# A change to a kernel

A Trainium2 kernel in Tile. Each change is traced through the code before it is run; then its result is given, and at the end why.

## The inputs

From the reference program:

~~~python
D_MODEL = 1024
BATCH = 1
SEQ = 2048
DEPTH = 2
CHUNK = 64
N_META = 16
Q_BLOCK = 128
HEAD_DIM = 64
SB_HEADS = 8
MLA_HEADS = 8
MLA_NOPE = 64
MLA_ROPE = 32
MLA_V = 64
MLA_Q_RANK = 256
MLA_KV_RANK = 256
ROPE_BASE = 10000.0
SWA_HEADS = 8
SWA_KV_HEADS = 2
WINDOW = 128
WINDOW_CHUNKS = WINDOW // CHUNK
BAND_BACK = WINDOW + CHUNK
FOX_HEADS = 8
FORGET_BIAS_INIT = 3.0
A_WIDTH = SB_HEADS * HEAD_DIM
B_WIDTH = MLA_HEADS * MLA_V
C_WIDTH = SWA_HEADS * HEAD_DIM
C_KV_WIDTH = SWA_KV_HEADS * HEAD_DIM
D_WIDTH = FOX_HEADS * HEAD_DIM
EVEN_WIDTH = A_WIDTH + B_WIDTH
ODD_WIDTH = C_WIDTH + D_WIDTH
EVEN_IN = 3 * A_WIDTH + MLA_Q_RANK + MLA_KV_RANK + MLA_ROPE + EVEN_WIDTH
ODD_IN = C_WIDTH + 2 * C_KV_WIDTH + 3 * D_WIDTH + FOX_HEADS + ODD_WIDTH
N_EVEN = (DEPTH + 1) // 2
N_ODD = DEPTH // 2
DN_ALPHA = (2 * DEPTH) ** 0.25
DN_BETA = (8 * DEPTH) ** -0.25
LN_EPS = 1e-5
RMS_EPS = 1e-6
NEG = -1e30
kernel_name = 'hybrid_chunk_causal_sb_mla_swa_fox'
def setup_inputs(seed: int = 0) -> dict:
    key = jax.random.key(seed)
    ks = jax.random.split(key, 15)
    nrm = lambda k, shape, scale: jax.random.normal(k, shape, jnp.float32) * scale
    return {
        'x': nrm(ks[0], (BATCH, SEQ, D_MODEL), 1.0),
        'meta_tokens': nrm(ks[1], (N_META, D_MODEL), 1.0),
        'w_in_even': nrm(ks[2], (N_EVEN, D_MODEL, EVEN_IN), D_MODEL ** -0.5),
        'g_cq': 1.0 + nrm(ks[3], (N_EVEN, MLA_Q_RANK), 0.02),
        'g_ckv': 1.0 + nrm(ks[4], (N_EVEN, MLA_KV_RANK), 0.02),
        'w_uq': nrm(ks[5], (N_EVEN, MLA_Q_RANK, MLA_HEADS * (MLA_NOPE + MLA_ROPE)), MLA_Q_RANK ** -0.5),
        'w_ukv': nrm(ks[6], (N_EVEN, MLA_KV_RANK, MLA_HEADS * (MLA_NOPE + MLA_V)), MLA_KV_RANK ** -0.5),
        'w_out_even': nrm(ks[7], (N_EVEN, EVEN_WIDTH, D_MODEL), DN_BETA * EVEN_WIDTH ** -0.5),
        'w_in_odd': nrm(ks[8], (N_ODD, D_MODEL, ODD_IN), D_MODEL ** -0.5),
        'b_forget': FORGET_BIAS_INIT + nrm(ks[9], (N_ODD, FOX_HEADS), 0.1),
        'sink_logits': nrm(ks[10], (N_ODD, SWA_HEADS), 0.5),
        'w_out_odd': nrm(ks[11], (N_ODD, ODD_WIDTH, D_MODEL), DN_BETA * ODD_WIDTH ** -0.5),
        'ln_gain': 1.0 + nrm(ks[12], (DEPTH, D_MODEL), 0.02),
        'ln_bias': nrm(ks[13], (DEPTH, D_MODEL), 0.02),
    }
def setup_inputs(seed=0):
    import zlib
    import numpy as np
    out = dict(_drawn_inputs(seed))
    spreads = {}
    factors = {'meta_tokens': 8.0,
     'g_cq': 8.0,
     'g_ckv': 8.0,
     'w_uq': 4.824,
     'w_ukv': 4.195,
     'b_forget': 64.0,
     'sink_logits': 24.509}
    for name, (base, spread) in spreads.items():
        noise = np.random.default_rng([zlib.crc32(name.encode()), seed]).standard_normal(out[name].shape)
        drawn = base * np.exp(spread * noise) if base else spread * noise
        out[name] = __import__('jax').numpy.asarray(drawn.astype(out[name].dtype))
    for name, factor in factors.items():
        out[name] = (out[name] * factor).astype(out[name].dtype)
    return out
~~~

## The kernel

This version passes the check below. Parts that the changes do not touch are left out, as marked.

~~~python
import heapq
from collections import deque
from contextlib import ExitStack
import numpy as np
import concourse.bass as bass
import concourse.tile as tile
from concourse import mybir
from concourse.bass_isa import ReduceOp
from concourse.masks import make_identity
F32 = mybir.dt.float32
F16 = mybir.dt.float16
BF16 = mybir.dt.bfloat16
# ... lines 13 to 17 left out
D = 1024
SEQ = 2048
META = 16
NT = SEQ + META
NTILE = SEQ // 128
NBLK = 4
NPAIR = 4
HD = 64
ROPE = 32
ALPHA = 4.0 ** 0.25
LN_EPS = 1e-5
RMS_EPS = 1e-6
TINY = 2.0 ** -20
# ... lines 31 to 37 stand in the diff
    return c0, (528 if t == 0 else 512)
# ... lines 39 to 66 left out
    def inv(self, s, mul=1.0):
        nc = self.nc
        r = self.scratch()
        nc.vector.tensor_scalar(
            r.bitcast(I32), s.bitcast(I32), -1.0, float(254 * 2 ** 23), ALU.mult, ALU.add
        )
        return self.scal(r, mul)
# ... lines 74 to 77 left out
    def scal(self, a, c):
        o = self.col()
        self.nc.vector.tensor_scalar(o, a, c, None, ALU.mult)
        return o
# ... lines 82 to 85 left out
class Flow:
# ... lines 87 to 90 left out
        self.load = dict.fromkeys("ADGS", 0.0)
# ... lines 92 to 99 stand in the diff
            self.kick(e)
    def kick(self, e):
        if self.q[e] and self.busy[e] <= self.t:
            _, _, ns, fn, then, lat = heapq.heappop(self.q[e])
            self.busy[e] = self.t + ns
            fn()
            def end():
# ... lines 107 to 112 left out
        end = self.t + ns
# ... lines 114 to 145 left out
    def get(self, fn, k=1):
        self.q.append((k, fn))
        self.pump()
    def free(self, k=1):
        self.used -= k
        self.pump()
# ... lines 152 to 158 left out
def act(n, ap=False, sb=False):
    return 0.834 * n + 50.0 + (93.0 if ap else 0.0) + (42.0 if sb else 0.0)
def dve(n):
# ... lines 162 to 167 stand in the diff
    with ExitStack() as ctx, tc.manual_schedule():
        K = Kern(tc, io, ctx)
        K.run(stop)
class Kern:
    def __init__(self, tc, io, ctx):
        self.tc, self.nc, self.io, self.ctx = tc, tc.nc, io, ctx
# ... lines 174 to 176 left out
        self.small = self.pool(ctx, "small", 8)
        self.ps = ctx.enter_context(tc.tile_pool(name="ps", bufs=2, space=PSUM))
        self.p2 = Pow2(nc, self.const, self.small)
# ... lines 180 to 186 left out
        self.half = c.tile([128, 1], F32, name="half")
# ... lines 188 to 193 stand in the diff
    def masks(self):
        nc = self.nc
        self.mask = {}
        for i, n in enumerate(("sb", "fox", "mla")):
            st = self.small.tile([128, 128], F32, name=f"mst{i}", tag="mst", bufs=1)
# ... lines 199 to 202 left out
    def pool(self, es, name, bufs=1, side="left"):
        return es.enter_context(self.tc.tile_pool(name=name, bufs=bufs, side=side, reuse_waits="tile"))
# ... lines 205 to 287 left out
        for ns in gen:
# ... lines 289 to 296 left out
    def poll(self, cond, fn, every=300.0):
        if cond():
            fn()
        else:
            self.f.at(every, lambda: self.poll(cond, fn, every))
    def psP(self):
        return self.ps.tile([128, 512], F32, name="psP", tag="P", bufs=2)
    def psS(self):
        return self.ps.tile([128, 512], F32, name="psS", tag="S", bufs=4)
    def psO(self):
        return self.ps.tile([128, 128], F32, name="psO", tag="O", bufs=2)
    def dma(self, out, in_, then=None, lat=DLAT, pr=None, eng=None):
        self.f.job("S", DMA, lambda: self.nc.sync.dma_start(out=out, in_=in_), then, pr, lat)
    def adma(self, out, in_, then=None, lat=DLAT, pr=None):
        self.f.job("A", 180.0, lambda: self.nc.scalar.dma_start(out=out, in_=in_), then, pr, lat)
    def pdma(self, out, in_, then=None, lat=DLAT, pr=None):
        self.f.job("G", 1050.0, lambda: self.nc.gpsimd.dma_start(out=out, in_=in_), then, pr, lat)
    def allreduce(self, m, then, pr=None):
        r = self.small.tile([128, 1], F32, name="amr", tag="amr")
        self.f.job("G", 400.0, lambda: self.nc.gpsimd.partition_all_reduce(r, m, 128, ReduceOp.absmax), lambda: then(r), pr)
    def absmax(self, out, src, axis, n, then, pr=None):
        self.f.job("D", dve(n), lambda: self.nc.vector.tensor_reduce(out, src, axis=axis, op=ALU.max, apply_absolute_value=True), then, pr)
    def split(self, src, s, hi, lo, n, then=None, pr=None):
# ... lines 320 to 322 left out
            lambda: f.job("D", dve(n), lambda: nc.vector.scalar_tensor_tensor(lo, src, s, hi, ALU.mult, ALU.subtract), then, pr), pr,
# ... lines 324 to 338 left out
            def fn():
                for j, st in enumerate(g.st):
                    nc.vector.tensor_reduce(mm[:, j:j + 1], st[:, :, :g.width], axis=AX.XY, op=ALU.max, apply_absolute_value=True)
                if k > 1:
                    nc.vector.tensor_reduce(mm[:, 0:1], mm[:, :k], axis=AX.X, op=ALU.max)
            f.job("D", k * dve(8 * g.width), fn, lambda: self.allreduce(mm[:, 0:1], lambda r: scale(g, r), f.t + LATE), f.t + LATE)
        def scale(g, r):
            def fn():
                g.s = self.p2.from_max(r)
            f.job("D", 250.0, fn, lambda: spl(g), f.t + LATE)
# ... lines 349 to 362 left out
    def group(self, src, width=128, norm=False):
        g = Bag()
        g.src = src if isinstance(src, list) else [src]
        g.width, g.norm, g.ready, g.nready = width, norm, False, False
        return g
    def maxnorm(self, parts, g, after=None):
        nc, f = self.nc, self.f
        mx = self.small.tile([128, 24], F32, name="nmx", tag="nmx", bufs=3)
# ... lines 371 to 378 left out
                e, ns, eng = "G", gps(k * n), nc.gpsimd
# ... lines 380 to 382 left out
            def fn():
                for kt in range(k):
                    nc.tensor.matmul(ps[:, :n], lhsT=self.ones, rhs=sq[:, kt, :n], start=kt == 0, stop=kt == k - 1)
# ... lines 386 to 392 left out
                    f.job("D", 100.0, lambda: nc.vector.tensor_reduce(mx[:, 23:24], mx[:, :len(parts)], axis=AX.X, op=ALU.max), root)
            f.job("D", dve(n), lambda: nc.vector.tensor_reduce(mx[:, i:i + 1], ps[:, :n], axis=AX.X, op=ALU.max), end)
        r = self.small.tile([128, 1], F32, name="nr", tag="nr")
        def root():
            f.job("G", 150.0, lambda: nc.gpsimd.tensor_tensor(r, mx[:, 23:24], self.half, ALU.pow), fin)
        def fin():
            def fn():
                g.nb = self.p2.mul(r, self.p2.inv(g.s), 1.02)
                g.nready = True
                if after:
                    after()
# ... lines 404 to 416 left out
    def mm3(self, out, kts, st, mv, n, cut=6):
# ... lines 418 to 426 left out
    def proj_T(self, wt, kts, col, mv, t, emit, width=128):
        for o, n in self.halves(t):
            yield from self.bank()
            ps = self.psP()
            hold = self.hold()
            yield from self.mm3(
                ps[:width, :n], kts, lambda kt, x: wt[x][:, kt, col:col + width],
                lambda kt, x: mv(x)[:, kt, o:o + n], n,
            )
            def end(hold=hold):
# ... lines 437 to 443 stand in the diff
        nc = self.nc
# ... lines 445 to 447 left out
        ps = self.psP()
        hold = self.hold()
# ... lines 450 to 468 left out
        yield acc
# ... lines 470 to 476 stand in the diff
        sc = lambda x: scale[64 * x:64 * x + 64] if ap else scale
        def emit(ps, o, n, end):
            pr = f.t - EARLY
            left = [2]
            hold = self.hold()
# ... lines 482 to 504 left out
    def late(self, blk, fn):
        b, self.blk = self.blk, blk
        fn()
        self.blk = b
    def q_block(self, wt, kts, col, mv, t, scale=QS):
# ... lines 510 to 513 left out
    def k_block(self, wt, kts, col, mv, t, scale=QS):
# ... lines 515 to 523 left out
        src = ps[:r, 0:128].rearrange("p (a b) -> p a b", b=64)
# ... lines 525 to 531 left out
        pr.V[u] = v
# ... lines 533 to 538 left out
    def vm_tile(self, pr):
# ... lines 540 to 542 left out
        def go():
            pr.VM = vm
            for j in range(8):
# ... lines 546 to 563 stand in the diff
            return [(SEQ, 0, True)]
# ... lines 565 to 582 left out
    def qk(self, ps, hd, u, spans, Q, KV, mask=None):
# ... lines 584 to 586 left out
        ns = 0.0
        first = True
# ... lines 589 to 603 left out
        end = c + w + (META if meta else 0)
# ... lines 605 to 615 left out
        e.it, e.pcol, e.hd, e.ch, e.first, e.last, e.done = it, pcol, hd, ch, first, last, done
# ... lines 617 to 620 left out
        e.pr = self.f.t
# ... lines 622 to 639 left out
        e.P, e.ready = P, True
# ... lines 641 to 645 left out
        p, it = e.p, e.it
# ... lines 647 to 651 left out
        p.nb = 2 * p.nt + (1 if p.hb else 0)
# ... lines 653 to 664 left out
                self.shl.get(lambda: self.pv_tile(p, self.hl.tile([128, 1152], F16, name="hl", tag="hl")))
# ... lines 666 to 679 left out
        for fn in p.wait:
# ... lines 681 to 683 left out
        it.hm = self.hl.tile([128, 1152], F16, name="hm", tag="hm", bufs=2)
        q, it.hmq = it.hmq, []
        for fn in q:
            fn()
    def pv_hi(self, e):
        nc, f, it, p = self.nc, self.f, e.it, e.p
# ... lines 690 to 704 left out
            def fn():
                if e.nt:
                    eng.tensor_tensor(t[:r, a + w:a + 2 * w], e.P[:r, e.pcol:e.pcol + w], t[:r, a:a + w], ALU.subtract)
                if e.meta:
                    eng.tensor_tensor(mb[:, :, 2 + e.hd, :], src, mb[:, :, e.hd, :], ALU.subtract)
# ... lines 710 to 719 left out
    def pv_tr(self, p):
        r = p.it.r
        p.p = self.pt.tile([128, 9, 128], F16, name="pt", tag="pt")
        p.ready = False
        self.mulq.append(p)
        def tr():
            self.nc.sync.dma_start_transpose(out=p.p[:, :p.nb, :r], in_=p.t[:r, :128 * p.nb])
        def got():
# ... lines 728 to 735 stand in the diff
            if it.po is None:
                if self.sO.full():
                    if not self.omul:
                        self.omul = True
                        self.sO.get(self.got_o)
# ... lines 741 to 751 left out
        nc, it, p, r = self.nc, x.it, x.p, x.it.r
# ... lines 753 to 768 left out
        it = Bag()
        it.u, it.r, it.pr = u, tile_cols(u)[1], pr
        it.po, it.hm, it.hmq, it.pack, it.lastpack = None, None, [], None, None
        it.t0 = self.f.t
        it.bias = self.lobias
# ... lines 774 to 779 left out
            f.job("G", gps(128), lambda: nc.gpsimd.tensor_tensor(t[:r, 1, :], m[:r], t[:r, 0, :], ALU.subtract),
                  lambda: f.at(SLACK, lambda: self.dma(self.io["mx"][c:c + r, pair], t[:r], done)))
        f.job("A", act(128, sb=True), lambda: nc.scalar.copy(t[:r, 0, :], m[:r]), lo)
    def sb_item(self, pr, u, done):
# ... lines 784 to 786 left out
        it = self.new_item(pr, u)
# ... lines 788 to 791 left out
            def fn():
                nc.vector.scalar_tensor_tensor(m[:r], it.po[:r], pr.fm[:r], pr.G[u][:r], ALU.mult, ALU.mult)
# ... lines 794 to 799 left out
        it.mix = mix
        for hd in range(2):
            prev = [None]
            left = [2] * (len(chs) - 1) + [1]
            def read(i, left=left):
                left[i] -= 1
                if not left[i]:
                    self.spc.free()
            for i, ch in enumerate(chs):
                n = ch[1] + (META if ch[2] else 0)
                while self.sS.full():
                    yield None
                self.sS.take()
# ... lines 813 to 819 stand in the diff
        r, pr = it.r, it.pr
# ... lines 821 to 823 left out
        def sig1():
            nc.scalar.activation(b[:r, 1:n + 1], ps[:r, :n], AF.Sigmoid, scale=pr.scn[:r])
# ... lines 826 to 841 left out
                f.job("D", dve(n), lambda: nc.vector.tensor_tensor(pc[:r, :n], ps[:r, :n], pc[:r, :n], ALU.mult), mulled, e.pr)
# ... lines 843 to 848 left out
    def sm_item(self, pr, u, mask, done):
        nc, f = self.nc, self.f
        while pr.VM is None:
# ... lines 852 to 858 stand in the diff
            while self.srow.full():
                yield None
            self.srow.take()
            row = self.rows.tile([128, NT], F32, name="srow", tag="srow")
            mx = self.small.tile([128, 8], F32, name="smx", tag="smx")
# ... lines 864 to 872 left out
            for i, ch in enumerate(chs):
# ... lines 874 to 880 left out
                def evac(ps=ps, n=n, o=o, j=j, sp=sp, row=row, mx=mx, hd=hd):
# ... lines 882 to 885 left out
                    else:
                        for x, (kb, ko, w, oo) in enumerate(sp):
                            nc.vector.tensor_tensor_reduce(
                                row[:r, o + oo:o + oo + w], ps[:r, oo:oo + w], pr.cum[kb][hd][:r, ko:ko + w],
                                1.0, -3e38, ALU.add, ALU.max, mx[:r, j + x:j + x + 1],
                            )
                def after(soft=soft):
                    self.sS.free()
                    soft.left -= 1
# ... lines 895 to 901 stand in the diff
                yield ns
    def sm_soft(self, it, hd, row, n, mx, nmx, es):
        nc, f, r = self.nc, self.f, it.r
        sc, nsc = it.pr.sc, it.pr.nsc
        pr = es[0].pr
        st = self.small.tile([128, 8], F32, name="smt", tag="smt")
        def fn():
            m = mx[:r, 0:1]
            if nmx > 1:
                nc.vector.tensor_reduce(st[:r, 0:1], mx[:r, :nmx], axis=AX.X, op=ALU.max)
# ... lines 912 to 937 stand in the diff
            def done():
# ... lines 939 to 944 left out
    def need(self, kb, qb):
        def fn(m):
            if m >= 16:
                return -1
            k = 4 * ((m - kb) // 4) + 3 if m >= kb else -1
            return max(k, m - qb)
        return fn
    def work_pools(self, es, tag, hl=3, pt=4, kp=5, vp=22, qp=2, gp=9):
        P = lambda n, b: self.pool(es, n + tag, b)
        self.hl = P("hl", hl)
        self.pt = P("pt", pt)
        self.mx = P("mx", 3)
        self.sg = P("sg", 2)
        self.kp = P("kp", kp)
        self.vp = P("vp", vp)
        self.qp = P("qp", qp)
        self.gp = P("gp", gp)
        self.shl, self.spt, self.shm = Slots(hl), Slots(pt), Slots(2)
    def load_x(self, es):
        nc, f, io = self.nc, self.f, self.io
        xp = self.pool(es, "xst", 1)
        st = [xp.tile([128, 8, blk_cols(t)[1]], F32, name=f"xst{t}") for t in range(NBLK)]
        mx = self.small.tile([128, 8], F32, name="xmx", tag="xmx", bufs=1)
# ... lines 968 to 976 left out
        def scale(r):
            def fn():
                self.sx = self.xn.s = self.p2.from_max(r)
            f.job("D", 250.0, fn, lambda: [spl(t) for t in range(NBLK)])
# ... lines 981 to 1001 left out
    def phase_sb(self):
        nc, io, f = self.nc, self.io, self.f
        es = ExitStack()
        hp = self.pool(es, "hT0", 1, "right")
        self.hT = [[hp.tile([128, 8, blk_cols(t)[1]], F16, name=f"h0_{x}_{t}") for t in range(NBLK)] for x in range(2)]
# ... lines 1007 to 1027 left out
        self.spc = Slots(3)
        def units(pr):
            g = pr.g
            def fn():
                pr.ug = self.p2.mul(self.sx, g["g"].s, QS)
                pr.uv = self.p2.mul(self.sx, g["v"].s, QS)
                pr.ugm = self.p2.mul(self.sx, g["m"].s, QS)
                pr.isg = self.p2.inv(pr.ug, QS)
                pr.isgm = self.p2.inv(pr.ugm, QS)
                self.ugm[pr.i] = pr.ugm
# ... lines 1038 to 1045 left out
            def fn():
                iqk = self.p2.inv(self.p2.mul(g["q"].s, g["k"].s))
                isx2 = self.p2.inv(self.p2.mul(self.sx, self.sx))
                pr.scp = self.p2.mul(iqk, isx2, 2.0 ** 50 * HD ** -0.5)
                pr.scn = self.p2.scal(pr.scp, -1.0)
# ... lines 1051 to 1099 left out
        A, P = [], []
# ... lines 1101 to 1119 left out
        nc, io, f = self.nc, self.io, self.f
# ... lines 1121 to 1134 left out
            def scale(r):
                def fn():
                    g.s = self.p2.from_max(r)
                f.job("D", 250.0, fn, spl)
# ... lines 1139 to 1151 left out
        p2, s = self.p2, [g.s for g in self.mg]
# ... lines 1153 to 1160 left out
    def cq_block(self, t, cqg, krg):
        nc, io, f = self.nc, self.io, self.f
        def tail(ps, pk, u, end):
# ... lines 1164 to 1192 left out
            def los():
                nc.vector.tensor_tensor(hl[:r, 512:1024], cn[:r, :512], hl[:r, 0:512], ALU.subtract)
                nc.vector.tensor_tensor(kb[:, :, 1, :], src, kb[:, :, 0, :], ALU.subtract)
            def tr():
                pt = self.pt.tile([128, 9, 128], F16, name="cpt", tag="pt")
                def got():
                    self.shl.free()
# ... lines 1200 to 1206 stand in the diff
            s3 = lambda: f.job("G", 300.0, root, s4, p)
# ... lines 1208 to 1216 left out
        def gen():
# ... lines 1218 to 1229 left out
            for u in self.tiles_of(t):
# ... lines 1231 to 1236 left out
                yield from self.proj_tok(
                    [(krg.w[0], 0, 64)], u, self.hmv(t), range(8),
                    lambda pk, end, u=u, box=box: tail(box[0][0], pk, u, lambda: [box[0][1](), end()]),
                )
            if t == 3:
                self.swst.free()
        return gen
# ... lines 1244 to 1250 stand in the diff
        qrp = self.pool(es, "qrp", 1)
        rp = self.pool(es, "rope", 1)
        k2p = self.pool(es, "k2p", 1)
        k2, kr3 = {}, {}
        for t in range(NBLK):
            c0, wd = blk_cols(t)
            kr3[t] = k2p.tile([128, wd], F16, name=f"kr3{t}")
            for r0 in (0, 64):
                self.dma(kr3[t][r0:r0 + 32, :], io["krT"][32:64, c0:c0 + wd])
            for y in range(2 if t == 0 else 1):
                a, b = k2[t, y] = [k2p.tile([128, wd], F16, name=f"k2{n}{t}{y}") for n in "ab"]
                for dst in (a[64:96], a[96:128], b[0:32], b[32:64]):
                    self.dma(dst, io["krT"][0:32, c0:c0 + wd])
        self.lobias = 0.0
# ... lines 1265 to 1267 left out
        for p in range(NPAIR):
            pr = Bag()
            pr.i = 4 + p
            pr.V, pr.G, pr.Q, pr.KV, pr.cum = {}, {}, {}, {}, None
            pr.VM = None
            pr.sc, pr.nsc = self.msc, self.mnsc
            pr.n = Bag()
            pr.n.s, pr.n.nready = self.mg[1].s, False
            pairs.append(pr)
# ... lines 1277 to 1283 stand in the diff
                f.at(80000, lambda: self.poll(lambda: self.wog.s is not None, lambda: self.wo_split(0)))
        for p, pr in enumerate(pairs):
            pr.fgready = False
# ... lines 1287 to 1312 left out
                f.job("G", 1200.0, lambda: nc.gpsimd.tensor_tensor(rq[0][:, :wd], rq[0][:, :wd], rq[1][:, :wd], ALU.add),
                      lambda: f.job("A", act(wd, sb=True), lambda: nc.scalar.copy(qr[t][0][:, :wd], rq[0][:, :wd]), lo))
            def lo():
                f.job("D", dve(wd), lambda: nc.vector.tensor_tensor(qr[t][1][:, :wd], rq[0][:, :wd], qr[t][0][:, :wd], ALU.subtract),
                      lambda: [fin(), hold()])
# ... lines 1318 to 1324 left out
                    f.job("D", dve(n), lambda: nc.vector.scalar_tensor_tensor(
                        rq[x][:, o:o + n], ps[:, :n], 2.0 ** -24, tb[x][:, o:o + n], ALU.mult, ALU.mult), got, f.t - EARLY)
                yield from self.proj_T(self.wq, kts, 512 + 256 * x + 64 * p, lambda y: cq[y][:, 0:2, :], t, ev)
        def pblock(p, t):
            pr = pairs[p]
            c0, wd = blk_cols(t)
            def gen():
# ... lines 1332 to 1334 left out
                load_cq(m + 1)
# ... lines 1336 to 1350 stand in the diff
                k2a, k2b = k2[(t, p % 2) if t == 0 else (t, 0)]
                yield from self.heads(
                    self.wk, kts, 128 * p, lambda y: cq[y][:, 2:4, :], t, self.fk,
                    (ka[0:64], kb[64:128]), (k2a[0:64], k2b[64:128]), ((ka[64:128], ka[0:64]), (kb[0:64], kb[64:128])),
                )
                pr.KV[t] = (ka, kb, None, k2a, k2b, kr3[t])
                qa, qb, q2a, q2b = [self.qp.tile([128, 528], F16, name=n, tag=n) for n in ("qa", "qb", "q2a", "q2b")]
                hold2 = self.hold()
                def q2r():
                    r0 = 64 * (p % 2)
                    def fn():
                        for x in range(2):
                            nc.vector.tensor_copy(q2a[64 + 32 * x:96 + 32 * x, :wd], qr[t][x][r0:r0 + 32, :wd])
                            nc.vector.tensor_copy(q2b[32 * x:32 + 32 * x, :wd], qr[t][x][r0 + 32:r0 + 64, :wd])
# ... lines 1365 to 1374 left out
                for u in self.tiles_of(t):
                    yield from self.proj_tok(
                        [(self.wk, 512 + 128 * p, 128)], u, lambda y: cq[y][:, 2:4, :], kts,
                        lambda ps, end, u=u: self.v_evac(ps, u, pr, end),
                    )
            return gen
        A, P = [], []
        for p in range(NPAIR):
            pr = pairs[p]
            for t in range(NBLK):
                A.append(self.ablock(
# ... lines 1386 to 1392 stand in the diff
        nc, io, f = self.nc, self.io, self.f
# ... lines 1394 to 1396 left out
        def one(kt):
            st = self.wst.tile([128, 8, 128], F32, name="wst", tag="wst").rearrange("p a b -> p (a b)")
            m = self.small.tile([128, 1], F32, name="amx", tag="amx")
            def scale(r):
                self.swst.free()
                def fn():
                    so[kt] = self.p2.from_max(r)
                    if len(so) == 8:
                        g.s = so
                f.job("D", 250.0, fn)
# ... lines 1407 to 1410 left out
        nc, io, f = self.nc, self.io, self.f
        g = self.wog
        sc = {}
# ... lines 1414 to 1434 left out
    def phase_out(self, layer):
        nc, io, f = self.nc, self.io, self.f
# ... lines 1437 to 1463 left out
        def load(i):
            c, r = tile_cols(tiles[i])
            xt = lp.tile([128, 1024], F32, name="xres", tag="xres")
            b = ld[i] = Bag()
            b.xt, b.ready = xt, 0
# ... lines 1469 to 1479 stand in the diff
            c, r = tile_cols(u)
            yield from self.until(lambda: i in ld and ld[i].ready == 2)
            mt, xt = ld[i].mt, ld[i].xt
            st = self.small.tile([128, 16], F32, name="bst", tag="bst")
            def half(ps, hf):
                sl = slice(512 * hf, 512 * hf + 512)
                def fn():
                    nc.vector.scalar_tensor_tensor(xt[:r, sl], ps[:r], g.iU[:r], xt[:r, sl], ALU.mult, ALU.add)
                    nc.vector.bn_stats(st[:r, 6 * hf:6 * hf + 6], xt[:r, sl])
                def after():
                    self.sP.free()
                    if hf == 1:
                        f.job("D", 250.0, stats, lambda: f.job("G", 150.0, root, norm))
                f.job("D", 2 * dve(520), fn, after)
# ... lines 1494 to 1506 left out
            def done(y):
# ... lines 1508 to 1512 left out
                hl = lp.tile([128, 2, 1024], F16, name="hhl", tag="hhl", bufs=2)
                t = tile_block(u)
# ... lines 1515 to 1527 stand in the diff
        self.stream(self.until(lambda: g.ready))
# ... lines 1529 to 1574 left out
    def phase_fox(self):
# ... lines 1576 to 1594 left out
        def units(pr):
            g = pr.g
# ... lines 1597 to 1606 stand in the diff
            def fn():
                pr.uqk = self.p2.mul(self.p2.mul(self.sh, g["q"].s, QS), self.p2.mul(self.sh, g["k"].s, QS), HD ** 0.5)
                pr.sc = self.p2.inv(pr.uqk)
                pr.nsc = self.p2.scal(pr.sc, -1.0)
            f.job("D", 400.0, fn, None, f.t - EARLY)
        def cums(pr, p, t):
            c0, wd = blk_cols(t)
            pr.cum[t] = []
            for hd in range(2):
# ... lines 1616 to 1622 stand in the diff
            pr = pairs[p]
            def gen():
# ... lines 1625 to 1635 left out
                for u in self.tiles_of(t):
                    def ev(ps, end, u=u):
                        r = tile_cols(u)[1]
                        if u == 16:
                            self.v_evac(ps, u, pr, end)
                            return
                        left = [2]
                        def half():
                            left[0] -= 1
# ... lines 1645 to 1651 stand in the diff
                    qk_units(pr)
                hold = self.hold()
                self.poll(lambda: self.cumready, lambda b=self.blk: self.late(b, lambda: [cums(pr, p, t), hold()]))
# ... lines 1655 to 1660 left out
        A, P = [], []
# ... lines 1662 to 1671 left out
    def phase_swa(self):
# ... lines 1673 to 1698 left out
        def units(pr):
            p, g = pr.p, pr.g
            bias = [bp.tile([128, 512], F32, name=f"bias{hd}", tag=f"bias{hd}") for hd in range(2)]
            def fn():
                pr.uqk = self.p2.mul(self.p2.mul(self.sh, g["q"].s, QS), self.p2.mul(self.sh, gk.s, QS), HD ** 0.5)
                pr.sc = self.p2.inv(pr.uqk)
# ... lines 1705 to 1714 stand in the diff
                    x = self.p2.scal(pr.uqk, 2.0 ** -(heads[hd] + 1))
                    nc.vector.scalar_tensor_tensor(bias[hd], tab[0], x, tab[1], ALU.mult, ALU.add)
                    pr.snk.append(self.p2.mul(sink[:, heads[hd]:heads[hd] + 1], pr.uqk))
            f.job("D", 2600.0, fn, lambda: self.poll(lambda: self.wog.s is not None, lambda: self.wo_split(1)) if p == 3 else None, f.t - EARLY)
        def pblock(p, t):
            pr = pairs[p]
            def gen():
# ... lines 1722 to 1733 left out
                yield from self.q_block(g["q"].w[0], range(8), 0, self.hmv(t), t)
# ... lines 1735 to 1741 stand in the diff
        for p in range(NPAIR):
            pr = pairs[p]
            for t in range(NBLK):
                A.append(self.ablock(self.tiles_of(t, False), lambda u, d, pr=pr: self.swa_item(pr, u, KV, sh, d)))
                P.append(pblock(p, t))
# ... lines 1747 to 1749 left out
    def swa_item(self, pr, u, KV, sh, done):
        nc, f = self.nc, self.f
        t = tile_block(u)
        nw = 256 if u < 15 else 128
# ... lines 1754 to 1760 stand in the diff
            kt = tile_block(u + i)
# ... lines 1762 to 1766 left out
        def head(hd, ps):
            row = self.rows.tile([128, 273], F32, name="wrow", tag="wrow")
            st = self.small.tile([128, 8], F32, name="smx", tag="smx")
            def sc():
                nc.vector.tensor_tensor_reduce(row[:, 0:nw], ps[:, 0:nw], pr.bias[hd][:, 0:nw], 1.0, -3e38, ALU.add, ALU.max, st[:, 0:1])
                mbias = pr.bias[hd][:, 256 + META * (15 - u):256 + META * (16 - u)]
                nc.vector.tensor_tensor_reduce(row[:, nw:n], ps[:, nw:n], mbias, 1.0, -3e38, ALU.add, ALU.max, st[:, 1:2])
                nc.vector.tensor_copy(row[:, n:n + 1], pr.snk[hd])
                nc.vector.tensor_copy(st[:, 2:3], pr.snk[hd])
# ... lines 1776 to 1790 stand in the diff
            def lo():
                d, g = dve(nw + 60), gps(nw + 60)
                eng, name, ns = (nc.vector, "D", d) if f.load["D"] + d < f.load["G"] + g else (nc.gpsimd, "G", g)
                def fn():
                    eng.tensor_tensor(hl[:, o + nw:o + 2 * nw], row[:, :nw], hl[:, o:o + nw], ALU.subtract)
                    eng.tensor_tensor(mb[:, :, 2 + hd, :], src, mb[:, :, hd, :], ALU.subtract)
                f.job(name, ns, fn, after, pri)
            def after():
                self.srow.free()
                left[0] -= 1
                if not left[0]:
                    self.spt.get(tr)
            f.job("A", act(nw, sb=True) + 80, hi, lo, pri)
# ... lines 1804 to 1810 stand in the diff
            def fn():
                for hd in range(2):
                    out = it.po[:, 64 * hd:64 * hd + 64]
                    for i in range(nt):
                        vt = sh.V[u + i]
                        a, b = 2 * nt * hd + i, 2 * nt * hd + nt + i
                        nc.tensor.matmul(out, lhsT=p[:, a, :], rhs=vt[:, hd, 0, :], start=i == 0 and hd == 0, stop=False)
                        nc.tensor.matmul(out, lhsT=p[:, a, :], rhs=vt[:, hd, 1, :], start=False, stop=False)
                        nc.tensor.matmul(out, lhsT=p[:, b, :], rhs=vt[:, hd, 0, :], start=False, stop=False)
                nc.tensor.matmul(it.po, lhsT=p[:, nb - 1, :], rhs=sh.VM, start=False, stop=True)
# ... lines 1821 to 1824 left out
        it.hl = self.hl.tile([128, 1152], F16, name="hl", tag="hl")
        for hd in range(2):
            while self.sS.full() or self.srow.full():
                yield None
            self.sS.take()
# ... lines 1830 to 1836 stand in the diff
    x = np.concatenate([f("meta_tokens"), f("x")[0]], 0)[::-1]
    A = {"xr": x}
# ... lines 1839 to 1916 left out
def kernel(**inputs):
# ... lines 1918 to 1920 left out
    A = _host(inputs)
# ... lines 1922 to 1932 left out
~~~

## The check

Each version is built for the chip and then run in the instruction-level simulator with its race detector on. The run must end, and the outputs must be finite and agree with the reference within bounds. A version can fail by a data race, a semaphore race, a deadlock, NaN or inf, wrong values, a read of memory that it has not written, or a refusal by the build. The simulator fills memory that was never written with NaN and refuses most reads of bytes that still belong to an earlier tile. Tile gives a tile its slot at its first write; tiles of one tag take their slots in the order in which the code first writes them, while other ready work may be reordered; a deadlock over slots is found when the kernel is built.

## Change 1, to the kernel above

~~~diff
--- before.py
+++ after.py
@@ -31,7 +31,8 @@
 BIG = 2.0 ** 100
 E15 = 2.0 ** 15
 QS = 2.0 ** -25
-LAT, DMA, DMAT, DLAT = 70.0, 650.0, 1240.0, 1700.0
+LAT = {"P": 190.0, "A": 145.0, "D": 140.0, "G": 65.0, "S": 0.0}
+DMA, DLAT = 560.0, 1850.0
 EARLY, LATE, XLOAD, SLACK = 3000.0, 20000.0, 4000.0, 1500.0
 def blk_cols(t):
     c0 = SEQ - 512 * (t + 1)
@@ -92,8 +93,9 @@
     def at(self, lag, fn):
         self.n += 1
         heapq.heappush(self.ev, (self.t + lag, self.n, fn))
-    def job(self, e, ns, fn, then=None, pr=None, lat=LAT):
+    def job(self, e, ns, fn, then=None, pr=None, lat=None):
         self.n += 1
+        lat = LAT[e] if lat is None else lat
         heapq.heappush(self.q[e], (self.t if pr is None else pr, self.n, ns, fn, then, lat))
         if e != "P":
             self.load[e] += ns
@@ -162,6 +164,8 @@
     return 1.042 * n + 69.0
 def gps(n):
     return 2.25 * n + 75.0
+def tr_ns(nb):
+    return 1230.0 if nb < 8 else 1300.0 if nb == 8 else 1410.0
 class Bag:
     pass
 def body(tc, io, stop=None):
@@ -188,6 +192,8 @@
         nc.vector.memset(self.half, 0.5)
         self.mhalf = c.tile([128, 1], F32, name="mhalf")
         nc.vector.memset(self.mhalf, -0.5)
+        self.alpha = c.tile([128, 1], F32, name="alpha")
+        nc.vector.memset(self.alpha, ALPHA)
         self.um = [None] * 8
         self.sS, self.sP, self.sO = Slots(4), Slots(2), Slots(2)
         self.pvq, self.trq, self.mulq = deque(), deque(), deque()
@@ -437,7 +443,7 @@
                 self.sP.free()
                 hold()
             blk = self.blk
-            self.f.at(LAT, lambda ps=ps, o=o, n=n, end=end: self.late(blk, lambda: emit(ps, o, n, end)))
+            self.f.at(LAT["P"], lambda ps=ps, o=o, n=n, end=end: self.late(blk, lambda: emit(ps, o, n, end)))
     def hmv(self, t):
         return lambda x: self.hT[x][t]
     def proj_tok(self, groups, u, mv, kts, emit, cut=12):
@@ -470,7 +476,7 @@
         def end():
             self.sP.free()
             hold()
-        self.f.at(LAT, lambda: emit(ps, end))
+        self.f.at(LAT["P"], lambda: emit(ps, end))
     def heads(self, wt, kts, col, mv, t, scale, his, los, extra=()):
         nc, f = self.nc, self.f
         ap = not isinstance(scale, float)
@@ -546,18 +552,16 @@
                 hd, part = j % 2, j // 4
                 self.adma(vm[16 * j:16 * j + 16, 64 * hd:64 * hd + 64], v[:META, hd, part, :], pr=f.t - EARLY)
         f.job("G", 200.0, lambda: nc.gpsimd.memset(vm, 0.0), go, f.t - EARLY)
-    def gate_exp(self, ps, r, col, isg, fq, out, end, first=None):
+    def gate(self, ps, r, col, hsg, end):
         nc, f = self.nc, self.f
         e = self.sg.tile([128, 256], F32, name="ge", tag="sg")
         g = self.gp.tile([128, 128], F32, name="g", tag="g")
         src = ps[:r, col:col + 128]
         p = f.t - EARLY
         def fn():
-            nc.vector.tensor_scalar(e[:r, :128], e[:r, :128], 1.0, 3e38, ALU.add, ALU.min)
-            nc.vector.reciprocal(e[:r, :128], e[:r, :128])
-            nc.vector.scalar_tensor_tensor(g[:r], src, fq[:r], e[:r, :128], ALU.mult, ALU.mult)
-        f.job("A", act(128, True), lambda: nc.scalar.activation(e[:r, :128], src, AF.Exp, scale=isg[:r]),
-              lambda: f.job("D", 3 * dve(110), fn, end, p), p)
+            nc.vector.scalar_tensor_tensor(g[:r], e[:r, :128], 1.0, src, ALU.add, ALU.mult)
+        f.job("A", act(128, True), lambda: nc.scalar.activation(e[:r, :128], src, AF.Tanh, scale=hsg[:r]),
+              lambda: f.job("D", dve(128), fn, end, p), p)
         return g
     def chunks(self, u):
         if u == 16:
@@ -728,8 +732,7 @@
             (self.shm if p.hb else self.shl).free()
             p.ready = True
             self.pump_mul()
-        ns = DMAT if p.nb > 2 else 700.0
-        self.f.job("S", ns, tr, got, p.pr, DLAT)
+        self.f.job("S", tr_ns(p.nb), tr, got, p.pr, DLAT)
     def pump_mul(self):
         while self.mulq and self.mulq[0].ready:
             it = self.mulq[0].it
@@ -813,7 +816,7 @@
                 ps = self.psS()
                 ns = self.qk(ps, hd, u, self.spans(ch), pr.Q[tile_block(u)], pr.KV, (self.mask["sb"], 128) if i == 0 else None)
                 e = self.pv(it, 0, hd, ch, i == 0, i == len(chs) - 1, None)
-                self.f.at(ns + LAT, lambda ps=ps, n=n, e=e, i=i, prev=prev, read=read: self.spc.get(lambda: self.sb_sig(ps, n, e, i, prev, read)))
+                self.f.at(ns + LAT["P"], lambda ps=ps, n=n, e=e, i=i, prev=prev, read=read: self.spc.get(lambda: self.sb_sig(ps, n, e, i, prev, read)))
                 yield ns
     def sb_sig(self, ps, n, e, i, prev, read):
         nc, f, it = self.nc, self.f, e.it
@@ -852,7 +855,8 @@
             yield None
         it = self.new_item(pr, u)
         r = it.r
-        it.rs = [None, None]
+        it.st = self.small.tile([128, 4], F32, name="ist", tag="ist")
+        it.sums = 2
         it.mix = lambda: self.sm_mix(it, pr, u, done)
         chs = self.chunks(u)
         for hd in range(2):
@@ -895,7 +899,7 @@
                     if not soft.left:
                         self.sm_soft(it, *soft.args)
                 es.append(self.pv(it, o, hd, ch, i == 0, i == len(chs) - 1, read))
-                f.at(ns + LAT, lambda n=n, evac=evac, after=after, e=es[-1], sp=sp: f.job("D", dve(n) + 70.0 * len(sp) - 10, evac, after, e.pr))
+                f.at(ns + LAT["P"], lambda n=n, evac=evac, after=after, e=es[-1], sp=sp: f.job("D", dve(n) + 70.0 * len(sp) - 10, evac, after, e.pr))
                 j += 1 if pr.cum is None else len(sp)
                 o += n
                 soft.args = (hd, row, o, mx, j, es)
@@ -912,26 +916,34 @@
                 m = st[:r, 0:1]
             nc.vector.tensor_scalar(st[:r, 1:2], m, nsc[:r], 10.0, ALU.mult, ALU.add)
         def ex():
-            nc.scalar.activation(row[:r, :n], row[:r, :n], AF.Exp, bias=st[:r, 1:2], scale=sc[:r], accum_out=st[:r, 2:3])
+            nc.scalar.activation(row[:r, :n], row[:r, :n], AF.Exp, bias=st[:r, 1:2], scale=sc[:r], accum_out=it.st[:r, hd:hd + 1])
         def after():
-            it.rs[hd] = st[:, 3:4]
-            f.job("D", 130.0, lambda: nc.vector.reciprocal(st[:r, 3:4], st[:r, 2:3]), None, pr)
+            self.sm_sum(it, pr)
             for e in es:
                 self.pv_ready(e, row)
         f.job("D", 200.0, fn, lambda: f.job("A", act(n, True, True) + 180, ex, after, pr), pr)
+    def sm_sum(self, it, pr):
+        nc, r = self.nc, it.r
+        it.sums -= 1
+        if it.sums:
+            return
+        def fn():
+            nc.vector.reciprocal(it.st[:r, 2:4], it.st[:r, 0:2])
+            nc.vector.tensor_scalar(it.st[:r, 2:4], it.st[:r, 2:4], it.pr.fq[:r], None, ALU.mult)
+        self.f.job("D", 270.0, fn, None, pr)
     def sm_mix(self, it, pr, u, done):
         nc, f, r = self.nc, self.f, it.r
         m = self.mx.tile([128, 128], F32, name="mixed", tag="mixed")
         def fn():
             for hd in range(2):
                 sl = slice(64 * hd, 64 * hd + 64)
-                nc.vector.scalar_tensor_tensor(m[:r, sl], it.po[:r, sl], it.rs[hd][:r], pr.G[u][:r, sl], ALU.mult, ALU.mult)
+                nc.vector.scalar_tensor_tensor(m[:r, sl], it.po[:r, sl], it.st[:r, 2 + hd:3 + hd], pr.G[u][:r, sl], ALU.mult, ALU.mult)
         def after():
             self.sO.free()
             self.store_mixed(m, u, pr.i, None)
             if done:
                 done()
-        f.job("D", 2 * dve(64), fn, after, it.t0)
+        f.job("D", 360.0, fn, after, it.t0)
     def ablock(self, tiles, item):
         def gen(n):
             left = [len(tiles)]
@@ -1200,7 +1212,7 @@
                     for x in range(2):
                         self.dma(io["cqT"][x][:, :, c:c + r], pt[:, 4 * x:4 * x + 4, :r])
                     self.dma(io["krT"][:, c:c + r], pt[:64, 8, :r], self.spt.free)
-                f.job("S", DMAT, lambda: nc.sync.dma_start_transpose(out=pt[:, :, :r], in_=hl[:r, :]), got, p, DLAT)
+                f.job("S", tr_ns(9), lambda: nc.sync.dma_start_transpose(out=pt[:, :, :r], in_=hl[:r, :]), got, p, DLAT)
             s6 = lambda: f.job("D", dve(512) + dve(64), los, lambda: self.spt.get(tr), p)
             s5 = lambda: f.job("A", act(600, sb=True), his, s6, p)
             s4 = lambda: f.job("D", 2 * dve(310), norm, lambda: [end(), s5()], p)
@@ -1244,7 +1256,7 @@
     def phase_mla(self):
         nc, io, f = self.nc, self.io, self.f
         es = ExitStack()
-        self.work_pools(es, "m", gp=2)
+        self.work_pools(es, "m", gp=2, qp=3, kp=6)
         self.rows = self.pool(es, "rowm", 3)
         self.srow = Slots(3)
         cqp = self.pool(es, "cqp", 2)
@@ -1277,7 +1289,7 @@
         def unit(p, pr):
             bv = self.p2.scal(pr.n.nb, 16.0)
             self.um[4 + p], fm = self.mix_units(bv, self.bgm[p], self.muv, self.ugm[p])
-            pr.fg = self.p2.scal(fm, E15)
+            pr.fq = self.p2.scal(fm, E15)
             pr.fgready = True
             if p == 3:
                 f.at(30000, lambda: self.wo_absmax(0))
@@ -1336,15 +1348,11 @@
                 g = self.gp.tile([128, 4, 128], F32, name="gl4", tag="gl4")
                 gm = self.gp.tile([16, 128], F32, name="glm", tag="glm", bufs=1) if t == 0 else None
                 hold = self.hold()
-                def scale():
-                    f.job("G", gps(512), lambda: nc.gpsimd.tensor_scalar(g, g, pr.fg, None, ALU.mult), hold)
-                    if gm is not None:
-                        f.job("G", gps(128), lambda: nc.gpsimd.tensor_scalar(gm, gm, pr.fg[:16], None, ALU.mult))
                 if t == 0:
                     self.dma(gm, io["gm"][p, SEQ:NT, :])
                     pr.G[16] = gm
                 self.dma(g, io["gm"][p, c0:c0 + 512, :].rearrange("(a b) d -> b a d", b=128),
-                         lambda: self.poll(lambda: pr.fgready, scale))
+                         lambda: self.poll(lambda: pr.fgready, hold))
                 for i in range(4):
                     pr.G[15 - 4 * t - i] = g[:, 3 - i, :]
                 ka, kb = [self.kp.tile([128, 528], F16, name=n, tag=n) for n in ("ka", "kb")]
@@ -1386,7 +1394,7 @@
                     self.tiles_of(t), lambda u, d, pr=pr: self.sm_item(pr, u, None if u == 16 else (self.mask["mla"], 64), d),
                 ))
                 P.append(pblock(p, t))
-        self.drive(A, P, self.need(5, 2))
+        self.drive(A, P, self.need(6, 3))
         f.flush()
         es.close()
     def wo_absmax(self, layer):
@@ -1469,11 +1477,11 @@
             def got():
                 b.ready += 1
             def scale():
-                f.job("G", 1200.0, lambda: nc.gpsimd.tensor_scalar(xt[:r], xt[:r], ALPHA, None, ALU.mult), got)
+                f.job("G", gps(1024), lambda: nc.gpsimd.tensor_tensor(xt[:r], xt[:r], self.alpha[:r].to_broadcast([r, 1024]), ALU.mult), got)
             self.dma(xt[:r], io["xr" if layer == 0 else "h1"][c:c + r, :], scale, 3000.0)
             def loadm():
                 mt = b.mt = mp.tile([128, 16, 128], F16, name="mt", tag="mt")
-                f.job("S", 2200.0, lambda: nc.sync.dma_start_transpose(out=mt[:, :, :r], in_=io["mx"][c:c + r].rearrange("c a b d -> c (a b d)")), got, None, DLAT)
+                f.job("S", 2900.0, lambda: nc.sync.dma_start_transpose(out=mt[:, :, :r], in_=io["mx"][c:c + r].rearrange("c a b d -> c (a b d)")), got, None, DLAT)
             smt.get(loadm)
         def tile_gen(i):
             u = tiles[i]
@@ -1515,13 +1523,13 @@
                 o = c - blk_cols(t)[0]
                 def tr():
                     for x in range(2):
-                        f.job("S", DMAT, lambda x=x: nc.sync.dma_start_transpose(out=self.hT[x][t][:, :, o:o + r], in_=hl[:r, x, :]))
+                        f.job("S", tr_ns(9), lambda x=x: nc.sync.dma_start_transpose(out=self.hT[x][t][:, :, o:o + r], in_=hl[:r, x, :]))
                 self.split(y[:r], self.sh[:r], hl[:r, 0, :], hl[:r, 1, :], 1024, tr)
             for hf in range(2):
                 yield from self.bank()
                 ps = self.psP()
                 yield from self.mm3(ps[:r], range(8), lambda kt, x: mt[:, 2 * kt + x, :r], lambda kt, x: g.w[x][:, kt, 512 * hf:512 * hf + 512], 512)
-                f.at(LAT, lambda ps=ps, hf=hf: half(ps, hf))
+                f.at(LAT["P"], lambda ps=ps, hf=hf: half(ps, hf))
             smt.free()
         for i in range(len(tiles)):
             sxt.get(lambda i=i: load(i))
@@ -1597,10 +1605,10 @@
             def fn():
                 ug = self.p2.mul(self.sh, g["g"].s, QS)
                 uv = self.p2.mul(self.sh, g["v"].s, QS)
-                pr.nisg = self.p2.scal(self.p2.inv(ug, QS), -1.0)
+                pr.hsg = self.p2.inv(ug, QS / 2)
                 b = [self.p2.mul(self.nh, g[n].nb) for n in "vg"]
                 self.um[pr.i], fm = self.mix_units(b[0], b[1], uv, ug)
-                pr.fq = self.p2.scal(fm, QS * E15)
+                pr.fq = self.p2.scal(fm, QS * E15 / 2)
             f.job("D", 1000.0, fn, None, f.t - EARLY)
         def qk_units(pr):
             g = pr.g
@@ -1616,7 +1624,7 @@
                 cm = cmp_.tile([128, 528], F32, name=f"cm{hd}", tag=f"cm{hd}")
                 hold = self.hold()
                 def scale(cm=cm, hold=hold):
-                    f.job("G", 1200.0, lambda: nc.gpsimd.tensor_scalar(cm[:, :wd], cm[:, :wd], pr.uqk, None, ALU.mult), hold)
+                    f.job("G", gps(wd), lambda: nc.gpsimd.tensor_tensor(cm[:, :wd], cm[:, :wd], pr.uqk.to_broadcast([128, wd]), ALU.mult), hold)
                 self.dma(cm[:, :wd], io["cum"][2 * p + hd:2 * p + hd + 1, c0:c0 + wd].to_broadcast([128, wd]), scale)
                 pr.cum[t].append(cm)
         def pblock(p, t):
@@ -1645,7 +1653,7 @@
                             if not left[0]:
                                 end()
                         self.v_evac(ps, u, pr, half)
-                        pr.G[u] = self.gate_exp(ps, r, 128, pr.nisg, pr.fq, pr.G, half)
+                        pr.G[u] = self.gate(ps, r, 128, pr.hsg, half)
                     yield from self.proj_tok([(g[n].w[0], 0, 128) for n in ("vg" if u < 16 else "v")], u, self.hmv(t), range(8), ev)
                 yield from self.until(lambda: g["k"].ready and g["q"].ready)
                 if t == 0:
@@ -1705,10 +1713,10 @@
                 pr.nsc = self.p2.scal(pr.sc, -1.0)
                 ug = self.p2.mul(self.sh, g["g"].s, QS)
                 uv = self.p2.mul(self.sh, gv.s, QS)
-                pr.nisg = self.p2.scal(self.p2.inv(ug, QS), -1.0)
+                pr.hsg = self.p2.inv(ug, QS / 2)
                 b = [self.p2.mul(self.nh, x.nb) for x in (gv, g["g"])]
                 self.um[p], fm = self.mix_units(b[0], b[1], uv, ug)
-                pr.fq = self.p2.scal(fm, QS * E15)
+                pr.fq = self.p2.scal(fm, QS * E15 / 2)
                 heads = (p, 4 + p)
                 pr.bias, pr.snk = bias, []
                 for hd in range(2):
@@ -1735,7 +1743,7 @@
                 pr.Q[t] = self.q
                 for u in self.tiles_of(t, False):
                     def ev(ps, end, u=u):
-                        pr.G[u] = self.gate_exp(ps, 128, 0, pr.nisg, pr.fq, pr.G, end)
+                        pr.G[u] = self.gate(ps, 128, 0, pr.hsg, end)
                     yield from self.proj_tok([(g["g"].w[0], 0, 128)], u, self.hmv(t), range(8), ev)
             return gen
         A, P = [], []
@@ -1754,7 +1762,8 @@
         nt = nw // 128
         n = nw + META
         it = Bag()
-        it.r, it.rs, it.t0 = 128, [None, None], f.t
+        it.r, it.sums, it.t0, it.pr = 128, 2, f.t, pr
+        it.st = self.small.tile([128, 4], F32, name="ist", tag="ist")
         pri = f.t
         spans = []
         for i in range(nt):
@@ -1776,15 +1785,14 @@
                 nc.vector.tensor_reduce(st[:, 3:4], st[:, 0:3], axis=AX.X, op=ALU.max)
                 nc.vector.tensor_scalar(st[:, 4:5], st[:, 3:4], pr.nsc, 10.0, ALU.mult, ALU.add)
             def ex():
-                nc.scalar.activation(row[:, :n + 1], row[:, :n + 1], AF.Exp, bias=st[:, 4:5], scale=pr.sc, accum_out=st[:, 5:6])
-            f.job("D", dve(n) + 500, sc, lambda: [self.sS.free(), f.job("A", act(n, True, True) + 180, ex, lambda: parts(hd, row, st), pri)], pri)
+                nc.scalar.activation(row[:, :n + 1], row[:, :n + 1], AF.Exp, bias=st[:, 4:5], scale=pr.sc, accum_out=it.st[:, hd:hd + 1])
+            f.job("D", dve(n) + 690, sc, lambda: [self.sS.free(), f.job("A", act(n, True, True) + 180, ex, lambda: parts(hd, row, st), pri)], pri)
         def parts(hd, row, st):
             o = 2 * nw * hd
             hl = it.hl
             mb = hl[:, 4 * nw:4 * nw + 128].rearrange("p (c s k) -> p c s k", c=2, s=4)
             src = row[:, nw:n].unsqueeze(1).to_broadcast([128, 2, META])
-            it.rs[hd] = st[:, 6:7]
-            f.job("D", 130.0, lambda: nc.vector.reciprocal(st[:, 6:7], st[:, 5:6]), None, pri)
+            self.sm_sum(it, pri)
             def hi():
                 nc.scalar.copy(hl[:, o:o + nw], row[:, :nw])
                 nc.scalar.copy(mb[:, :, hd, :], src)
@@ -1804,7 +1812,7 @@
         def tr():
             nb = 4 * nt + 1
             p = self.pt.tile([128, 9, 128], F16, name="pt", tag="pt")
-            f.job("S", DMAT, lambda: nc.sync.dma_start_transpose(out=p[:, :nb, :], in_=it.hl[:, :128 * nb]),
+            f.job("S", tr_ns(nb), lambda: nc.sync.dma_start_transpose(out=p[:, :nb, :], in_=it.hl[:, :128 * nb]),
                   lambda: [self.shl.free(), self.sO.get(lambda: mult(p, nb))], pri, DLAT)
         def mult(p, nb):
             it.po = self.psO()
@@ -1830,7 +1838,7 @@
             self.srow.take()
             ps = self.psS()
             ns = self.qk(ps, hd, u, spans, pr.Q[t], KV)
-            f.at(ns + LAT, lambda hd=hd, ps=ps: head(hd, ps))
+            f.at(ns + LAT["P"], lambda hd=hd, ps=ps: head(hd, ps))
             yield ns
 def _host(inputs):
     f = lambda n: np.asarray(inputs[n], dtype=np.float32)
~~~

### Trace

**Step 1. The diff, in order.**
- `LAT` becomes a per-engine dict, `DMAT` goes, and `DMA`, `DLAT` get new numbers. `job` looks up `LAT[e]`. `tr_ns` is new.
- `self.alpha` is a new [128, 1] F32 constant.
- `f.at(LAT...)` sites become `LAT["P"]`.
- `gate_exp` becomes `gate`: Tanh replaces Exp, add, reciprocal; `fq` leaves the gate.
- `sm_item`, `sm_soft`, `swa_item`: sums go to `it.st` ([128, 4], tag `ist`); `sm_sum` makes one reciprocal and multiplies by `pr.fq`.
- `sm_mix` takes its scalar from `it.st[:r, 2 + hd:3 + hd]`.
- `phase_mla`: `work_pools(es, "m", gp=2, qp=3, kp=6)`, `pr.fg` becomes `pr.fq`, the scaling of `gl4` and `glm` goes, `drive` gets `need(6, 3)`.
- `phase_out` and `cums`: GpSimd `tensor_scalar` becomes `tensor_tensor` with a broadcast column.
- `units` in fox and swa: `hsg` replaces `nisg`, and `fq` is halved.

**Step 2. Cost constants.** Does any arithmetic use of the old scalar `LAT` survive? The printed uses are `f.at(LAT["P"], ...)` and `ns + LAT["P"]`, and `job` has `lat = LAT[e] if lat is None else lat`, with all five letters P, A, D, G, S present. `DMAT` is replaced at each printed site. These numbers alter the emission order, not data.

**Step 3. The gate's arithmetic.** Old: src · fq / (1 + exp(−src·isg)). New: (tanh(src·isg/2) + 1) · src, with fq/2 applied later. Since sigmoid(z) = (1 + tanh(z/2))/2, `hsg = inv(ug, QS / 2)` and `QS * E15 / 2` agree. The instruction reads `e` from SBUF and `src` from PSUM, so there is one PSUM tensor input, as VectorE allows. `e[:r, :128]` is written by the Tanh ACTIVATE in the job just before. Tanh is bounded, so the old clamp at 3e38 has no successor to need.

**Step 4. The sums.** Who writes `it.st` before it is read? `ex` for hd 0 writes column 0 and for hd 1 column 1. `it.sums = 2` falls to 0 on the second call, and only then does the reciprocal read 0:2 and write 2:4. The mix reads column 2 + hd after PV, which follows `pv_ready`, called after `sm_sum` has queued its job. `it.pr.fq` exists in swa through `it.pr = pr`, in fox through `units`, and in MLA through `unit`, guarded by `poll(lambda: pr.fgready, hold)`. Moving the factor from the gate to the scalar keeps the product po · fq/sum · G.

**Step 5. GpSimd operands.** `self.alpha[:r].to_broadcast([r, 1024])` and `pr.uqk.to_broadcast([128, wd])` lie in SBUF and are fp32, so no PSUM is touched. `alpha` is memset at setup. The results equal the old multiply.

**Step 6. What `need` now promises.** `need(kb, qb)` returns the last attention block that must be finished before projection block m may proceed: `k = 4 * ((m - kb) // 4) + 3 if m >= kb else -1`, then `max(k, m - qb)`. The body of `drive` is left out; this reading fits the pool counts, because block m reuses the Q slot of block m − qb and the K slot of m − kb.
- m = 2: was max(−1, 0) = 0; now max(−1, −1) = −1.
- m = 5: was max(3, 3) = 3; now max(−1, 2) = 2.
- m = 15: was max(11, 13) = 13; now max(11, 12) = 12.

`qa`..`q2b` with 3 slots and `ka`, `kb` with 6 match the new numbers. Do the other tags filled by `pblock` and read by attention match too?

**Step 7. `gl4`.** `g = self.gp.tile([128, 4, 128], F32, name="gl4", tag="gl4")` has no `bufs`, so it takes the pool's `gp=2`, which the diff leaves at 2. Each block makes one.
- Block 0 takes slot 0, block 1 slot 1, block 2 slot 0 again.
- Block 2's `self.dma(g, io["gm"]...)` is its first write and must wait until every reader of block 0's tile has finished. Those readers are the mixes, `pr.G[u][:r, sl]`, of attention block 0.
- The old bound 0 put those mixes ahead of the DMA. The new bound −1 does not.

Is the later order harmless because Tile adds a wait? The DMA goes through `self.nc.sync.dma_start`. Under `tc.manual_schedule()`, that wait sits in SP's stream at the place where it was emitted. Attention block 0's mixes need `it.po`, which needs transposed P from `nc.sync.dma_start_transpose` in `pv_tr`, on the same SP stream. The Trainium skill says a DMA engine waits on no semaphore; the issuing sequencer waits before dispatch. So SP stands at the `gl4` wait, the transposes behind it are never issued, the mixes never run, and the slot is never released. That is a cycle.

**Step 8. Can the premature order be reached?** Attention block 0 needs projection block 0, which keeps a `hold` until `fgready`; projection blocks 1 and 2 are now bounded by −1 only. The same opening recurs all along: m = 5 takes block 3's slot once block 2 is finished, while block 3, the longest of its pair, is still open. The `gl4` load is emitted early in each block, before its projections. No printed Slots guard covers `gl4`.

**Step 9. `V`.** `vp=22` is unchanged. Pair 0 makes 5 + 4 + 4 + 4 = 17 tiles and block 4 makes 5, so 22 in all. Under the old bound block 5 waited for attention block 3; now it waits only for block 2, and would want tiles 23 to 26 while attention block 3 still reads pair 0's V. The V tile line is left out, but the count 22 equals the old bound exactly, so this looks like a second instance of the same fault.

**Step 10. Space and remaining tags.** `qp` adds 4 × 1056 = 4224 bytes per partition, `kp` adds 2 × 1056 = 2112, and `ist` is small. The total cannot be formed from the printed lines. `glm` has `bufs=1` and comes back at m = 4, where the bound is 1, after block 0; that one closes.

**Step 11. Weighing.** The arithmetic changes hold. The lookahead was widened to three Q blocks and six K blocks while `gl4` stayed at two slots, and probably V at 22. A load on SP would then wait for reads that depend on later SP transposes. The build's slot check is expected to report this cycle before any value is computed. The forecast is a deadlock.

Verdict before the run: it deadlocks (chance of passing: 7 in 100).

### Result

The version deadlocked.

~~~text
DeadlockException: Deadlock detected!
Tile gl4_21275 (needed by I-21304, InstDMACopy from kernel.py::315) is waiting for a slot of tag 'gl4' (without tag= or offset=, a tile's tag is its name) of pool 'gpm' (bufs=2); all of that tag's slots are held by gl4_20793, gl4_20963.
If the tiles on a line above must be live at the same time, raise bufs= for their tag or give some of them another tag.
  line 1937, in kernel: with tile.TileContext(nc) as tc:
~~~

## Trying a fix

Step 7: gl4_21275 is block 2's load; gl4_20793 and gl4_20963, blocks 0 and 1, fill bufs=2. `need(6, 3)` needs three slots. Its 6 also outruns V's 22 (step 9) and `k2[(t, 0)]`, one copy per t above 0; 5 suits both.

~~~diff
--- before.py
+++ after.py
@@ -1257,5 +1257,5 @@
         nc, io, f = self.nc, self.io, self.f
         es = ExitStack()
-        self.work_pools(es, "m", gp=2, qp=3, kp=6)
+        self.work_pools(es, "m", gp=2, qp=3)
         self.rows = self.pool(es, "rowm", 3)
         self.srow = Slots(3)
@@ -1346,5 +1346,5 @@
                 cq = cqt[m]
                 load_cq(m + 1)
-                g = self.gp.tile([128, 4, 128], F32, name="gl4", tag="gl4")
+                g = self.gp.tile([128, 4, 128], F32, name="gl4", tag="gl4", bufs=3)
                 gm = self.gp.tile([16, 128], F32, name="glm", tag="glm", bufs=1) if t == 0 else None
                 hold = self.hold()
@@ -1395,5 +1395,5 @@
                 ))
                 P.append(pblock(p, t))
-        self.drive(A, P, self.need(6, 3))
+        self.drive(A, P, self.need(5, 3))
         f.flush()
         es.close()
~~~

Block m reuses the `gl4` slot of block m - 3, whose attention `need(5, 3)` awaits. Block 5 again awaits attention block 3, so 22 V tiles and the single `k2` copies should suffice. The third slot adds 2048 bytes per partition and `kp=5` returns 2112, so space falls by 64 bytes. What remains is a left-out tag sized for two query blocks, or a fault elsewhere in the change, such as live `ist` tiles. A pass is likelier than not. Chance of passing: 75 in 100.

The patched version passed the check.

The run confirms that three `gl4` slots with `need(5, 3)` build and pass; the patched version was not run on a chip. The patch cures the fault. It gives up the sixth K slot and its lookahead. No hunk was tested alone, so neither the V shortage nor the `k2` overwrite is proven. That the bound waits for attention blocks is read into the left-out `drive`, and V's use of 22 slots into its left-out tile line. The message gives no block numbers, so that its three `gl4` tiles belong to blocks 0, 1 and 2 is likely, not shown.

## Why change 1 failed

The rule that decides the case comes from the message and from the check's description of Tile: a tag has as many slots as its `bufs`, and a tile gets its slot at its first write. Before the change, `need(5, 2)` matched the two `gl4` slots, so an older block's mixes were emitted ahead of the load that took its slot. The reading of `drive`, and with it the closing half of the cycle, is likely; its body is left out.

On a chip. The build stops while the instructions are being ordered, so no program exists and nothing reaches a chip.

On a chip. The build stops while the instructions are being ordered, so no program exists and nothing reaches a chip.

The trace in hindsight. Steps 6 to 8 decided it: the bounds for m = 2, 5 and 15 recount correctly. The result settles step 8's doubt whether the early order is reached. Steps 6 and 8 read `drive` without its body; step 9 rests on the unseen V tile line.

Step 9's 22 tiles recount (17 + 5). In the patched version m = 5 again waits for attention block 3, so that shortage does not arise.

Step 10 missed `k2`. It keeps two copies only for t = 0, so under `need(6, 3)` m = 5 could rewrite `k2[(1, 0)]` after attention block 2, likely while block 3 of pair 0 still needs it (not run). `need(5, 3)` protects it in the patched version. A return to six K blocks would need a second copy for t = 1 and, likely, more than 22 V slots.

To carry over. When a change widens how far a producer may run ahead, list every tag and persistent tile that each produced block fills, and compare its slot or copy count with how many of its tiles the new distance keeps live at once, not only for the pools the change enlarges.
